# A change to a kernel

A Trainium2 kernel in Tile. Each change is traced through the code before it is run; then its result is given, and at the end why.

## The inputs

From the reference program:

~~~python
D_MODEL = 1024
BATCH = 1
SEQ = 1024
DEPTH = 1
HEAD_DIM = 64
N_HEADS_DIL = 8
N_HEADS_SB = 8
D_DIL = N_HEADS_DIL * HEAD_DIM
D_SB = N_HEADS_SB * HEAD_DIM
D_MIX = D_DIL + D_SB
DILATION_PATTERNS = ((128, 1), (512, 4), (2048, 16))
SB_BLOCK = 128
N_GROUPS = 4
EXPERTS_PER_GROUP = 8
N_EXPERTS = N_GROUPS * EXPERTS_PER_GROUP
TOP_K = 2
D_FF_EXPERT = D_MODEL // 2
MOE_BLOCK = 128
NORM_EPS = 1e-6
kernel_name = "hymba_dilated_stickbreak_hmoe_block"
_drawn_inputs = setup_inputs
def setup_inputs(seed: int = 0) -> dict:
    key = jax.random.key(seed)
    ks = jax.random.split(key, 16)
    d = D_MODEL
    def nrm(k, shape, std):
        return jax.random.normal(k, shape, jnp.float32) * std
    return {
        "x": nrm(ks[0], (BATCH, SEQ, d), 1.0),
        "c": nrm(ks[1], (BATCH, d), 1.0),
        "w_ada": nrm(ks[2], (DEPTH, d, 6 * d), 0.5 * d ** -0.5),
        "b_ada": nrm(ks[3], (DEPTH, 6 * d), 0.02),
        "g_mix": 1.0 + nrm(ks[4], (DEPTH, d), 0.02),
        "w_in": nrm(ks[5], (DEPTH, d, 3 * D_MIX), d ** -0.5),
        "g_dil_out": 1.0 + nrm(ks[6], (DEPTH, D_DIL), 0.02),
        "g_sb_out": 1.0 + nrm(ks[7], (DEPTH, D_SB), 0.02),
        "w_out": nrm(ks[8], (DEPTH, D_MIX, d), D_MIX ** -0.5),
        "g_ffn": 1.0 + nrm(ks[9], (DEPTH, d), 0.02),
        "w_group": nrm(ks[10], (DEPTH, d, N_GROUPS), d ** -0.5),
        "w_expert": nrm(ks[11], (DEPTH, d, N_EXPERTS), d ** -0.5),
        "w_gate": nrm(ks[12], (DEPTH, N_EXPERTS, d, D_FF_EXPERT), d ** -0.5),
        "w_up": nrm(ks[13], (DEPTH, N_EXPERTS, d, D_FF_EXPERT), d ** -0.5),
        "w_down": nrm(ks[14], (DEPTH, N_EXPERTS, D_FF_EXPERT, d), D_FF_EXPERT ** -0.5),
        "g_final": 1.0 + nrm(ks[15], (d,), 0.02),
    }
def setup_inputs(seed=0):
    import zlib
    import numpy as np
    out = dict(_drawn_inputs(seed))
    spreads = {}
    factors = {'g_mix': 6.093, 'g_dil_out': 8.0, 'g_sb_out': 8.0, 'g_ffn': 6.319, 'g_final': 2.863}
    for name, (base, spread) in spreads.items():
        noise = np.random.default_rng([zlib.crc32(name.encode()), seed]).standard_normal(out[name].shape)
        drawn = base * np.exp(spread * noise) if base else spread * noise
        out[name] = __import__('jax').numpy.asarray(drawn.astype(out[name].dtype))
    for name, factor in factors.items():
        out[name] = (out[name] * factor).astype(out[name].dtype)
    return out
~~~

## The kernel

This version passes the check below. Parts that the changes do not touch are left out, as marked.

~~~python
import numpy as np
import concourse.bass as bass
import concourse.bacc as bacc
import concourse.tile as tile
from concourse import mybir
from concourse.bass_utils import run_bass_kernel_spmd
F32 = mybir.dt.float32
F32R = mybir.dt.float32r
BF16 = mybir.dt.bfloat16
I32 = mybir.dt.int32
U32 = mybir.dt.uint32
AF = mybir.ActivationFunctionType
ALU = mybir.AluOpType
AX = mybir.AxisListType
PSUM = bass.MemoryType.PSUM
DRAM = bass.MemoryType.DRAM
T = 1024
D = 1024
KT = 8
NE = 32
CAP = 96
EPS = 1e-6
NSLOT = 49
ROW = 1028
BIG = 1.0e30
L7 = 3
OSP = 24
LDS = [10, 11, 12, 13, 14, 15, 18, 24, 30, 36, 36]
PACE = 3
VADD = 2
XA, TA, DA = 6, 4, 5
LLX = 36
SLX = 4
LT = 24
PLO = ()
class Units:
    def __init__(self, items=()):
        self.items = [i if isinstance(i, tuple) else (i, 1, None) for i in items]
        self.total = sum(i[1] for i in self.items)
        self.spent = 0
    def upto(self, frac):
        while self.items and self.spent + self.items[0][1] / 2 <= frac * self.total:
            fn, cost, ready = self.items[0]
            if ready is not None and not ready():
                return
            self.items.pop(0)
            self.spent += cost
            fn()
    def take(self, n):
        for _ in range(n):
            fn, cost, _ = self.items.pop(0)
            self.spent += cost
            fn()
    def rest(self):
        self.take(len(self.items))
def build(nc, tc, I, out, cap=CAP):
    from contextlib import ExitStack
    ctx = ExitStack()
    pool = lambda name, bufs, **kw: ctx.enter_context(tc.tile_pool(name=name, bufs=bufs, **kw))
    cp = pool("const", 1)
# ... lines 61 to 65 left out
    V, A, G, PE = nc.vector, nc.scalar, nc.gpsimd, nc.tensor
    GATE = [0]
    def load(dst, src):
        d = nc.sync.dma_start(dst, src)
        if not GATE[0]:
            return
        queue_after(d, act_now())
    def act_now():
        return next(i for i in reversed(nc.cur_bb.bb.instructions) if i.engine == mybir.EngineType.Activation)
    def queue_after(d, ins):
        tc.add_manual_dep(d.ins, ins.name, mybir.DependencyInfo(
            mybir.DependencyClass.Sync, mybir.DependencyReason.DATA), reason="order of transfers")
    def slot(name, dt=F32):
        return up.tile([128, ROW], dt, name=name, tag="u")[:, :1024]
    def bank(name, shape=(128, 512)):
        return pB.tile(list(shape), F32, name=name, tag="b")
    def wide(name):
        return pS.tile([128, 1024], F32, name=name, tag="S")
    def f32(ap):
        return ap.bitcast(F32)
    ident = cp.tile([128, 128], F32, name="ident")
    identb = cp.tile([128, 128], BF16, name="identb")
    negb = cp.tile([128, 128], BF16, name="negb")
    trib = cp.tile([128, 128], BF16, name="trib")
    onesb = cp.tile([128, 128], BF16, name="onesb")
    ones = cp.tile([128, 128], F32, name="ones")
    iot = cp.tile([128, NE], F32, name="iot")
    tid = cp.tile([128, KT], I32, name="tid")
    cols = cp.tile([128, 80], F32, name="cols")
    wr = cp.tile([128, KT, 36], F32, name="wr")
    eps = cp.tile([128, 1], F32, name="eps")
# ... lines 97 to 101 left out
    modc = cp.tile([128, 48], F32, name="modc")
    amix = cp.tile([128, KT], F32, name="amix")
    affn = cp.tile([128, KT], F32, name="affn")
# ... lines 105 to 107 left out
    def rsqrt(dst, ss, n, scale):
        t = sp.tile([128, 4, n], F32, name="rs", tag="rs%d" % n)
        v, h, u, q = (t[:, i] for i in range(4))
        V.tensor_scalar(v, ss, scale, EPS, op0=ALU.mult, op1=ALU.add)
        V.tensor_scalar(q.bitcast(I32), v.bitcast(I32), -0.5, 1597463007.0, op0=ALU.mult, op1=ALU.add)
        V.tensor_scalar(h, v, -0.5, None, op0=ALU.mult)
        for i in range(3):
            if n == 1:
                V.scalar_tensor_tensor(u, q, h, q, op0=ALU.mult, op1=ALU.mult)
            else:
                V.tensor_mul(u, q, q)
                V.tensor_mul(u, u, h)
            V.scalar_tensor_tensor(dst if i == 2 else q, u, 1.5, q, op0=ALU.add, op1=ALU.mult)
# ... lines 121 to 131 left out
    def ada(v, k):
        w = slot(f"wada{v}_{k}")
        r = v * 1024 + k * 128
        load(w, I["w_adaT"][r:r + 128, :])
        return w
    def ada_red(w, v, k):
        V.tensor_tensor_reduce(w, w, sc, op0=ALU.mult, op1=ALU.add, scale=1.0, scalar=0.0,
                               accum_out=modc[:, v * 8 + k:v * 8 + k + 1])
    def load_wqk(i):
        raw = slot(f"wqk{i}")
        load(raw, I["wqk"][i])
        return raw
    def load_wv(m, s):
        raw = slot(f"wv{m}_{s}")
        load(raw, I["wv"][m, :, s * 1024:(s + 1) * 1024])
        return raw
# ... lines 148 to 160 left out
    for tt in range(KT):
        PE.matmul(ssx[:, tt:tt + 1], sq[0][:, tt * 128:(tt + 1) * 128], ones[:, 0:1], start=True, stop=True)
    def mod_k(k):
        ada_red(wa[k][0], 1, k)
        ada_red(wa[k][1], 0, k)
        V.tensor_add(mod3[:, 0:2, k], mod3[:, 0:2, k], bad3[:, 0:2, k])
        V.scalar_tensor_tensor(amix[:, k:k + 1], modc[:, 8 + k:9 + k], 1.0, g_mix[:, k:k + 1],
                               op0=ALU.add, op1=ALU.mult)
    mod_k(0)
    rx = cp.tile([128, KT], F32, name="rx")
# ... lines 171 to 189 left out
    acc = dp.tile([T, D], F32, name="acc")
    rows = dp.tile([4, 1024], F32, name="rows")
    def ada_units():
        us = []
        st = {}
        def fetch(v, k):
            st[v, k] = ada(v, k)
        def red(v, k):
            ada_red(st[v, k], v, k)
# ... lines 199 to 201 left out
        def fin():
            V.tensor_add(modc[:, 16:48], modc[:, 16:48], b_ada[:, 16:48])
            V.scalar_tensor_tensor(affn, modc[:, 32:40], 1.0, g_ffn, op0=ALU.add, op1=ALU.mult)
            for i, src in enumerate((modc[:, 16:24], affn, modc[:, 24:32], modc[:, 40:48])):
                nc.sync.dma_start(rows[i].rearrange("(k p) -> p k", p=128), src)
        us.append(fin)
        return us
    def split(raw, name, hi=A, lo=V):
        h = slot(name + "h", F32R)
        l = slot(name + "l", F32R)
        (A.copy if hi is A else hi.tensor_copy)(h, raw)
        lo.tensor_sub(l, raw, f32(h))
        return h, l
    QK = {}
    def qk_alloc(p, which):
        if which == 0:
            QK[p] = dict(sa=slot(f"sa{p}", F32R), sb=slot(f"sb{p}", F32R))
        else:
            QK[p].update(ka=slot(f"ka{p}", F32R), kb=slot(f"kb{p}", F32R), kl=slot(f"kl{p}", F32R))
# ... lines 221 to 235 left out
        st = {}
        def fetch(which):
            st["raw", which] = load_wqk(2 * p + which)
        def prep(which):
            hi, lo = split(st.pop(("raw", which)), f"w{which}{p}")
            st[which] = (hi.rearrange("p (k c) -> p k c", k=KT), lo.rearrange("p (k c) -> p k c", k=KT))
# ... lines 242 to 260 left out
    VV = {}
    def v_units(m):
        st = {}
        def fetch():
            for s in (0, 1):
                st["raw", s] = load_wv(m, s)
        def prep():
            for s in (0, 1):
                hi, lo = split(st.pop(("raw", s)), f"wv{m}_{s}", hi=V)
                st["h", s] = hi.rearrange("p (k c) -> p k c", k=4)
                st["l", s] = lo.rearrange("p (k c) -> p k c", k=4)
# ... lines 272 to 286 left out
    oT_dram = dp.tile([4, 128, 4, 256], F32, name="oT_dram")
# ... lines 288 to 290 left out
    S, P, PT = {}, {}, {}
    def info(s):
        p, i = divmod(s, 16)
        if p == KT - 1:
            return p, 2 * (3 - i // 4) + i % 4 // 2, i % 2, False
        return p, i // 2, i % 2, p < 4
    def load_bias(p):
        for hd in (0, 1):
            Bt[p, hd] = slot(f"B{p}_{hd}")
            load(Bt[p, hd], I["bias"][2 * p + hd])
    def qk(s_):
        p, qb, hd, dil = info(s_)
        t = QK[p]
        L = T - 128 * qb
# ... lines 305 to 309 left out
        for c0 in range(0, L, 512):
# ... lines 311 to 316 left out
            if not last:
                PE.matmul(s[:, 0:128], identb, negb, start=False, stop=True)
    def soft_a(s_):
        p, qb, hd, dil = info(s_)
        L = T - 128 * qb
        s = S.pop(s_)[:, :L]
        e = slot(f"P{s_}")
        P[s_] = [e]
        if dil:
            e = e[:, :L]
            st = sp.tile([128, 4], F32, name=f"st{s_}", tag="st", bufs=4)
            V.tensor_tensor_reduce(e, s, Bt[p, hd][:, :L], op0=ALU.add, op1=ALU.min, scale=-0.125,
                                   scalar=BIG, accum_out=st[:, 0:1])
            A.activation(e, e, AF.Exp, bias=st[:, 0:1], scale=-1.0, accum_out=st[:, 2:3])
            P[s_].append(st)
        else:
            k = slot(f"K{s_}")
            A.activation(k[:, :L], s, AF.Sigmoid, scale=-0.125)
            A.activation(e[:, :L], s, AF.Sigmoid, scale=0.125)
            P[s_].append(k)
    def soft_b(s_):
        p, qb, hd, dil = info(s_)
        L = T - 128 * qb
        b, k = P[s_]
        if dil:
            V.reciprocal(k[:, 3:4], k[:, 2:3])
            V.tensor_scalar_mul(b[:, :L], b[:, :L], k[:, 3:4])
        else:
            V.tensor_tensor_scan(k[:, :L], k[:, :L], k[:, :L], 1.0, op0=ALU.mult, op1=ALU.bypass)
            V.tensor_mul(b[:, 1:L], b[:, 1:L], k[:, 0:L - 1])
    def trans(s_):
# ... lines 348 to 350 left out
        if qo == 0:
            PT[p, g, hd] = [slot(f"PT{s_}_{x}").rearrange("p (j q) -> p j q", j=4)
                            for x in range((nj + 3) // 4)]
        e = P.pop(s_)[0]
        for x in range((nj + 3) // 4):
            j0, j1 = max(4 * x, qo), min(4 * x + 4, nj)
# ... lines 357 to 362 left out
            if dil or (s_ + x) % 4 == 0:
                A.activation(dst, tp[:, j0 - 4 * x:j1 - 4 * x, :], AF.Copy)
            else:
                V.tensor_copy(dst, tp[:, j0 - 4 * x:j1 - 4 * x, :])
    def pv(p, g):
        nj = KT - 2 * g
        ps = bank(f"o{p}_{g}", (128, 256))
# ... lines 370 to 377 left out
        order = list(range(1, nj)) + [0]
        pt = [PT.pop((p, g, hd)) for hd in (0, 1)]
        for n, jl in enumerate(order):
            j = 2 * g + jl
            w = 256 if jl else 128
            for hd in (0, 1):
                c = (p % 2) * 128 + hd * 64
                PE.matmul(ps[hd * 64:hd * 64 + 64, 0:w], VV[p // 2][j // 4][:, j % 4, c:c + 64],
                          pt[hd][jl // 4][:, jl % 4, 0:w],
                          start=(n == 0), stop=(n == nj - 1))
        A.activation(dst, ps, AF.Copy)
        squares(p, g, dst)
        if p == 7:
            split_o(1, g, OG.pop(g), slice(3, 4))()
        elif p < 4 and g == 3:
            nc.sync.dma_start(oT_dram.rearrange("g r i q -> r i g q")[:, p], OT.pop(p))
    def squares(p, g, src):
        grp = p // 4
        if p % 4 == 0 and grp not in osum:
            osum[grp] = slot(f"osum{grp}").rearrange("p (g q) -> p g q", g=4)
        if p % 4 == 0:
            G.tensor_mul(osum[grp][:, g], src, src)
        else:
            sq = sp.tile([128, 256], F32, name=f"osq{p}_{g}", tag="osq", bufs=1)
            G.tensor_mul(sq, src, src)
            G.tensor_add(osum[grp][:, g], osum[grp][:, g], sq)
    for grp in (0, 1):
        r_out[grp] = cp.tile([128, KT], F32, name=f"r_out{grp}")
    def norm_tiles(grp, t0, t1):
        ss = bank(f"sso{grp}_{t0}", (128, KT))
        for tt in range(t0, t1):
            PE.matmul(ss[:, tt:tt + 1], osum[grp][:, tt // 2, tt % 2 * 128:tt % 2 * 128 + 128], ones[:, 0:1],
                      start=True, stop=True)
        rsqrt(r_out[grp][:, t0:t1], ss[:, t0:t1], t1 - t0, 1.0 / 512)
    bc = {}
    WO, OS, X1 = {}, {}, {}
    def load_bc(i, name):
        bc[name] = slot("bc_" + name)
        load(bc[name], rows[i:i + 1, :].broadcast_to([128, 1024]))
    def load_wo(k):
        WO[k] = slot(f"wo{k}")
        load(WO[k], I["w_out"][k * 128:(k + 1) * 128, :])
    def gate_wo(k, eng):
        eng.tensor_mul(WO[k], WO[k], bc["gate"])
    def split_wo(k):
        raw = WO[k]
        hi, lo = WO[k] = (slot(f"wo{k}h", F32R), slot(f"wo{k}l", F32R))
        A.activation(hi, raw, AF.Copy, scale=g_out[:, k:k + 1])
        return lambda: V.scalar_tensor_tensor(lo, raw, g_out[:, k:k + 1], f32(hi), op0=ALU.mult, op1=ALU.subtract)
    OS = {}
    def load_o(g):
        OT["d", g] = slot(f"oTr{g}").rearrange("p (i q) -> p i q", i=4)
        load(OT["d", g], oT_dram[g])
    def split_o(grp, g, raw, part=slice(0, 4)):
        if (grp, g) not in OS:
            OS[grp, g] = tuple(slot(f"o{grp}{g}{n}", F32R).rearrange("p (i q) -> p i q", i=4) for n in "hl")
        hi, lo = OS[grp, g]
        A.activation(hi[:, part], raw[:, part], AF.Copy)
        return lambda: V.tensor_sub(lo[:, part], raw[:, part], f32(hi[:, part]))
    def load_x1(tt, src):
        X1[tt] = slot(f"x1_{tt}")
        load(X1[tt], src[tt * 128:tt * 128 + 128, :])
    def out_mm(grp, tt, h):
        g, c = tt // 2, slice(tt % 2 * 128, tt % 2 * 128 + 128)
        n = slice(h * 512, h * 512 + 512)
        o = bank(f"op{grp}_{tt}_{h}")
        oh, ol = OS[grp, g]
        for i in range(4):
            wh, wl = WO[grp * 4 + i]
            PE.matmul(o, oh[:, i, c], wh[:, n], start=(i == 0), stop=False)
            PE.matmul(o, oh[:, i, c], wl[:, n], start=False, stop=False)
            PE.matmul(o, ol[:, i, c], wh[:, n], start=False, stop=(i == 3))
        if grp == 1 and tt % 2 == 0 and h == 0:
            norm_tiles(1, tt, tt + 2)
        V.scalar_tensor_tensor(X1[tt][:, n], o, r_out[grp][:, tt:tt + 1], X1[tt][:, n],
                               op0=ALU.mult, op1=ALU.add)
    def x1_store(tt):
        nc.sync.dma_start(acc[tt * 128:tt * 128 + 128, :], X1.pop(tt))
    TL = [6, 7, 4, 5, 2, 3, 0, 1]
    def out_units():
        us = []
        put = lambda f, cost=0: us.append((f, cost, None))
        low = {}
        def start():
            GATE[0] = 1
            load_bc(0, "gate")
            for k in range(4):
                load_wo(k)
            load_o(3)
            load_o(2)
            for tt in TL[:2]:
                load_x1(tt, I["x"])
        def wsplit(k):
            low["w", k] = split_wo(k)
        def osplit(g):
            low["o", g] = split_o(0, g, OT.pop(("d", g)))
        put(start)
        put(lambda: None, 2)
        put(lambda: gate_wo(0, V))
        put(lambda: gate_wo(1, G))
        put(lambda: osplit(3))
        put(lambda: (wsplit(0), gate_wo(2, V)), 1)
        put(lambda: (low.pop(("o", 3))(), low.pop(("w", 0))(), wsplit(1), gate_wo(3, G)), 1)
        put(lambda: (low.pop(("w", 1))(), wsplit(2)), 1)
        put(lambda: (low.pop(("w", 2))(), wsplit(3)), 1)
        put(lambda: low.pop(("w", 3))())
        for n, tt in enumerate(TL):
            k, g = 4 + n // 2, tt // 2
# ... lines 486 to 497 left out
            if n % 2 == 0:
                if g > 0:
                    put(lambda g=g: low.pop(("o", g - 1))())
                if k > 4:
                    put(lambda k=k: low.pop(("w", k - 1))())
            else:
                put(lambda k=k: wsplit(k))
            put(lambda t=tt: x1_store(t))
        put(lambda: low.pop(("w", 7))())
        return us
    h2d = dp.tile([T, ROW], F32, name="h2d")
    lst = dp.tile([cap * NE, 1], I32, name="lst")
    ini = cp.tile([cap, NE], I32, name="ini")
    G.memset(ini, 4095)
    nc.sync.dma_start(lst.rearrange("(s e) c -> s (e c)", e=NE), ini)
    csum = cp.tile([128, NE], BF16, name="csum")
    G.memset(csum, 0.0)
    wov = cp.tile([128, NE, KT], F32, name="wov")
    lg8s = [cp.tile([128, 8], F32, name=f"lg8_{i}") for i in (0, 1)]
    for t8 in lg8s:
        G.memset(t8, -BIG)
    R = {}
    scat = []
    def small(tt, shape, name, dt=F32):
        return sp.tile([128] + list(shape), dt, name=f"{name}{tt}", tag=name)
    def route0(tt):
        h2 = H2.pop(tt)
        h2T = slot(f"h2T_{tt}")
        for x in (0, 1):
            tp = bank(f"h2p{tt}_{x}")
            for i in range(4):
                k = 4 * x + i
                PE.transpose(tp[:, i * 128:(i + 1) * 128], h2[:, k * 128:(k + 1) * 128], ident)
            A.activation(h2T[:, x * 512:(x + 1) * 512], tp, AF.Copy)
        R[tt] = h2T
    def logits(tt):
        h2T = R[tt]
        lt = bank(f"lt{tt}", (36, 128))
        for k in range(KT):
            PE.matmul(lt, wr[:, k, :], h2T[:, k * 128:(k + 1) * 128], start=(k == 0), stop=(k == KT - 1))
        lts = h2T[:36, 0:128]
        A.activation(lts, lt, AF.Copy)
        R[tt] = lts
    def route1(tt):
# ... lines 542 to 547 left out
        V.max(out=mg, in_=lg8)
        V.max_index(ig, mg, lg8)
        V.tensor_copy(igf, ig[:, 0:1])
        pen, lge = z([4], "pen"), z([NE], "lge")
        V.tensor_scalar(pen, iot[:, 0:4], igf, -BIG, op0=ALU.not_equal, op1=ALU.mult)
        V.tensor_tensor(lge.rearrange("p (g e) -> p g e", g=4), lp[:, 4:36].rearrange("p (g e) -> p g e", g=4),
                        pen.unsqueeze(2).broadcast_to([128, 4, 8]), op=ALU.add)
        me, ie, ief = z([8], "me"), z([8], "ie", U32), z([2], "ief")
        V.max(out=me, in_=lge)
        V.max_index(ie, me, lge)
        V.tensor_copy(ief, ie[:, 0:2])
        o1, o2, cc = z([NE], "o1"), z([NE], "o2"), z([NE], "cc", BF16)
        V.tensor_scalar(o1, iot, ief[:, 0:1], None, op0=ALU.is_equal)
        V.scalar_tensor_tensor(cc, iot, ief[:, 1:2], o1, op0=ALU.is_equal, op1=ALU.add)
        V.tensor_scalar(o2, iot, ief[:, 1:2], None, op0=ALU.is_equal)
        nm, eg, sg, e2 = z([2], "nm"), z([4], "eg"), z([1], "sg"), z([1], "e2")
        G.tensor_scalar(nm[:, 0:1], mg[:, 0:1], -1.0, None, op0=ALU.mult)
        G.tensor_scalar(nm[:, 1:2], me[:, 0:1], -1.0, None, op0=ALU.mult)
        A.activation(eg, lg8[:, 0:4], AF.Exp, bias=nm[:, 0:1], scale=1.0, accum_out=sg)
        A.activation(e2, me[:, 1:2], AF.Exp, bias=nm[:, 1:2], scale=1.0)
        R[tt] = dict(o1=o1, o2=o2, cc=cc, ief=ief, sg=sg, e2=e2)
    def route2(tt):
        z = lambda *a: small(tt, *a)
        r = R[tt]
        o1, o2, cc, ief = r["o1"], r["o2"], r["cc"], r["ief"]
        rp = bank(f"rk{tt}", (128, NE))
        PE.matmul(rp, trib, cc, start=True, stop=False)
        PE.matmul(rp, onesb, csum, start=False, stop=True)
        rk, j1 = z([2], "rk"), z([NE], "j1")
        V.tensor_tensor_reduce(j1, o1, rp, op0=ALU.mult, op1=ALU.add, scale=1.0, scalar=0.0,
                               accum_out=rk[:, 0:1])
        V.tensor_tensor_reduce(j1, o2, rp, op0=ALU.mult, op1=ALU.add, scale=1.0, scalar=0.0,
                               accum_out=rk[:, 1:2])
        ov, ds_, di = z([2], "ov"), z([2], "ds"), z([2], "di", I32)
        V.tensor_scalar(ov, rk, float(cap), 1.0e6, op0=ALU.is_ge, op1=ALU.mult)
        V.scalar_tensor_tensor(ds_, rk, float(NE), ief, op0=ALU.mult, op1=ALU.add)
        V.tensor_add(di, ds_, ov)
        V.tensor_add(csum, csum, cc)
        for c in (0, 1):
            g = G.indirect_dma_start(out=lst[:], out_offset=bass.IndirectOffsetOnAxis(ap=di[:, c:c + 1], axis=0),
                                     in_=tid[:, tt:tt + 1], in_offset=None, bounds_check=cap * NE - 1,
                                     oob_is_err=False)
            for p in scat:
                tc.declare_no_dep(g.ins, p, reason="each place is taken once")
            scat.append(g.ins)
        r["rk"] = rk
    def route3(tt):
        z = lambda *a: small(tt, *a)
        r = R.pop(tt)
        sg, e2, ief, rk = r["sg"], r["e2"], r["ief"], r["rk"]
        den, w, ext = z([1], "den"), z([2], "w"), z([4], "ext")
# ... lines 599 to 605 left out
        V.tensor_copy(ext[:, 3:4], ief[:, 1:2])
        nc.sync.dma_start(h2d[tt * 128:tt * 128 + 128, 1024:ROW], ext)
        ov, j1 = z([2], "ovw"), z([NE], "j2")
        G.tensor_scalar(ov, rk, float(cap), None, op0=ALU.is_ge)
        G.tensor_mul(ov, ov, w)
        G.tensor_scalar(j1, r["o1"], ov[:, 0:1], None, op0=ALU.mult)
        G.tensor_scalar(wov[:, :, tt], r["o2"], ov[:, 1:2], None, op0=ALU.mult)
        G.tensor_add(wov[:, :, tt], wov[:, :, tt], j1)
    H2 = {}
    def norm2(tt):
        c = slice(tt * 128, tt * 128 + 128)
        x1 = X1.pop(tt)
        nc.sync.dma_start(acc[c, :], x1)
        h2 = slot(f"h2_{tt}")
        ss2 = sp.tile([128, 2], F32, name=f"ss2_{tt}", tag="ss2")
        r2 = sp.tile([128, 1], F32, name=f"r2_{tt}", tag="r2")
        for h in (0, 1):
            n = slice(h * 512, h * 512 + 512)
            A.activation(h2[:, n], x1[:, n], AF.Square, accum_out=ss2[:, h:h + 1])
        H2[tt] = (x1, h2, ss2, r2)
    def norm2b(tt, late):
        c = slice(tt * 128, tt * 128 + 128)
        x1, h2, ss2, r2 = H2[tt]
        V.tensor_add(ss2[:, 0:1], ss2[:, 0:1], ss2[:, 1:2])
        rsqrt(r2, ss2[:, 0:1], 1, 1.0 / D)
        for h in (0, 1):
            n = slice(h * 512, h * 512 + 512)
            V.scalar_tensor_tensor(h2[:, n], x1[:, n], r2, bc["a"][:, n], op0=ALU.mult, op1=ALU.mult)
            (V if late or h < VADD else G).tensor_add(h2[:, n], h2[:, n], bc["sh"][:, n])
        nc.sync.dma_start(h2d[c, 0:1024], h2)
        H2[tt] = h2
    EW, ES, XE, ST = {}, {}, {}, {}
    fetched = []
    order = [("G", 0, k) for k in range(KT)]
    order.insert(XA, ("X", 1, 0))
    for e in range(NE):
        nxt = [("G", e + 1, k) for k in range(KT)] if e + 1 < NE else []
        if e + 2 < NE:
            nxt.insert(XA, ("X", e + 2, 0))
        order += nxt[:TA] + [("T", e, 0)] + nxt[TA:DA] + [("D", e, f) for f in range(4)] + [("Y", e, 0)] + nxt[DA:]
    wseq = [o for o in order if o[0] in "GD"]
    wpos = {o: n for n, o in enumerate(wseq)}
    loaded, splitted, after = [0], [0], [None]
    def load_to(n):
        while loaded[0] < min(n, len(wseq)):
            kind, e, i = wseq[loaded[0]]
            c = i if kind == "G" else KT + i
            w = slot(f"ew{e}_{c}")
            d = nc.sync.dma_start(w, I["we"][e, :, c * 1024:(c + 1) * 1024])
            if after[0] is None:
                queue_after(d, act_now())
                if len(fetched) >= PACE:
                    queue_after(d, fetched[-PACE])
                fetched.append(d.ins)
            else:
                queue_after(d, after[0])
            EW[kind, e, i] = w
            loaded[0] += 1
    def split_to(n):
        while splitted[0] < min(n, len(wseq)):
            o = wseq[splitted[0]]
            ES[o] = split(EW.pop(o), "es%s%d_%d" % o, lo=G if splitted[0] % 12 in PLO else V)
            splitted[0] += 1
    PRE = [0]
    def end_units():
        p0 = lambda f: (f, 0, None)
        us = [p0(lambda: (load_bc(1, "a"), load_bc(2, "sh"), load_x1(TL[0], acc), load_x1(TL[1], acc)))]
        for n in range(KT + 3):
            rdy = (lambda g=TL[n] // 2: g in ready) if n < KT else None
            if n < KT:
                us.append((lambda t=TL[n]: out_mm(1, t, 0), 2, rdy))
                if n + 2 < KT:
                    us.append(p0(lambda t=TL[n + 2]: load_x1(t, acc)))
            if 1 <= n <= KT:
                us.append(p0(lambda t=TL[n - 1], n=n: norm2b(t, n >= KT - 1)))
            if 2 <= n < KT + 2:
                us.append((lambda t=TL[n - 2]: logits(t), 1, None))
            if n < KT:
                us.append((lambda t=TL[n]: (out_mm(1, t, 1), norm2(t)), 2, None))
            if 2 <= n < KT + 2:
                us.append(p0(lambda t=TL[n - 2]: route1(t)))
            if 1 <= n <= KT:
                us.append((lambda t=TL[n - 1]: route0(t), 0.5, None))
            if n >= 3:
                us.append(p0(lambda t=TL[n - 3]: route2(t)))
                us.append(p0(lambda t=TL[n - 3]: route3(t)))
            us.append(p0(lambda n=n: load_to(LOADS[n])))
        return us
    LOADS = LDS
    jobs = {0: qk_units(1), 1: qk_units(2) + v_units(1), 2: qk_units(3), 3: qk_units(4) + v_units(2),
# ... lines 696 to 709 left out
    for k in range(KT):
# ... lines 711 to 713 left out
        V.tensor_scalar(xT[k], xT[k], amix[:, k:k + 1], modc[:, k:k + 1], op0=ALU.mult, op1=ALU.add)
        A.activation(a, xT[k], AF.Copy)
        if k + 1 < KT:
            mod_k(k + 1)
# ... lines 718 to 726 left out
        for i in (0, 1):
            hi, lo = wsp[i]
            for half in (0, 1):
                c = slice(half * 512, half * 512 + 512)
                ps = pw[i][:, c]
                PE.matmul(ps, hi[:, k, :], a[:, c], start=(k == 0), stop=False)
                PE.matmul(ps, lo[:, k, :], a[:, c], start=False, stop=False)
                PE.matmul(ps, hi[:, k, :], b[:, c], start=False, stop=(k == KT - 1))
        wh, wl = (w[:, k % 4] for w in wsp[2 + k // 4])
        for tt in range(KT):
            c = slice(tt * 128, tt * 128 + 128)
            ps = pb[tt // 2][:, (tt % 2) * 256:(tt % 2) * 256 + 256]
            PE.matmul(ps, a[:, c], wh, start=(k == 0 and tt % 2 == 0), stop=False)
            PE.matmul(ps, a[:, c], wl, start=False, stop=False)
            PE.matmul(ps, b[:, c], wh, start=False, stop=(k == KT - 1 and tt % 2 == 1))
    au = ada_units()
    for i, u in enumerate(au):
        work[i // 11].insert(3 * (i % 11) + 2, u)
    ou = out_units()
    OSPLIT = OSP
    work[6] += ou[:OSPLIT]
    work[7] = ou[OSPLIT:] + end_units()
    nc.sync.dma_start(wr, I["wr"])
    cst = slot("cst")
    nc.sync.dma_start(cst[:, 0:256], I["masks"])
    V.tensor_copy(negb, cst[:, 0:128])
    V.tensor_copy(trib, cst[:, 128:256])
    V.tensor_copy(identb, ident)
    G.iota(iot, pattern=[[1, NE]], base=0, channel_multiplier=0, allow_small_or_imprecise_dtypes=True)
    G.iota(tid, pattern=[[128, KT]], base=0, channel_multiplier=1)
    VV[0] = [slot(f"v0_{s_}").rearrange("p (t c) -> p t c", t=4) for s_ in (0, 1)]
    for i in range(4):
        (V.tensor_copy if i % 2 else A.copy)(VV[0][i // 2][:, 2 * (i % 2):2 * (i % 2) + 2],
                                             pb[i].rearrange("p (t c) -> p t c", t=2))
    for which in (0, 1):
        qk_alloc(0, which)
        for half in (0, 1):
            c = slice(half * 512, half * 512 + 512)
            qk_evac(0, which, c, pw[which][:, c])
    units = Units(work[0])
    units.take(5)
    NS = 128
    LAG = 2
    pend, last, fresh, late = list(range(NS)), [], set(), []
    for s_ in range(NS + L7 + 1):
        if s_ < NS:
            p, i = divmod(s_, 16)
            wgt = [0.35 + (T - 128 * info(16 * p + j)[1]) / 1024 for j in range(16)]
            tot = sum(wgt)
            if i == 0 and p:
                units.rest()
                units = Units(work[p])
            if i == 0 and p < 3:
                load_bias(p + 1)
            qk(s_)
# ... lines 782 to 792 left out
        for t in todo:
            trans(t)
            pend.remove(t)
            pp, qb, hd, dil = info(t)
            if pp == 7 and qb % 2 == 1 and hd == 0:
                late.append(split_o(1, qb // 2, OG[qb // 2], slice(0, 3)))
        if s_ < NS:
            units.upto(sum(wgt[:i + 1]) / tot)
        else:
            units.upto(1.0)
        for t in last:
            pp, qb, hd, dil = info(t)
            if qb % 2 == 1 and hd == 1:
                pv(pp, qb // 2)
                if pp == 7:
                    fresh.add(qb // 2)
        last = todo
        if s_ == 64 + 8:
            norm_tiles(0, 0, KT)
    ready.update(fresh)
    units.rest()
    load_bc(3, "gate2")
    ls = cp.tile([cap, NE], I32, name="ls")
    G.dma_start(ls, lst.rearrange("(s e) c -> s (e c)", e=NE))
    def load_x(e):
        xe = up.tile([128, ROW], F32, name=f"xe{e}", tag="u")
        G.memset(xe[:cap], 0.0)
        g = G.indirect_dma_start(out=xe[:cap], out_offset=None, in_=h2d[:],
                                 in_offset=bass.IndirectOffsetOnAxis(ap=ls[:, e:e + 1], axis=0),
                                 bounds_check=T - 1, oob_is_err=False)
        XE[e] = xe
        if e == 1:
            after[0] = g.ins
    def xpose(e):
        xe = XE.pop(e)
        xh, xl = slot(f"xh{e}", F32R), slot(f"xl{e}", F32R)
        xh = xh[:, :KT * cap].rearrange("p (k t) -> p k t", k=KT)
        xl = xl[:, :KT * cap].rearrange("p (k t) -> p k t", k=KT)
        for s in (0, 1):
            tp = bank(f"xp{e}_{s}", (128, 4, cap))
            for i in range(4):
                k = 4 * s + i
                PE.transpose(tp[:, i, :], xe[:cap, k * 128:(k + 1) * 128], ident[:cap, :cap])
            A.activation(xh[:, 4 * s:4 * s + 4], tp, AF.Copy)
            V.tensor_sub(xl[:, 4 * s:4 * s + 4], tp, f32(xh[:, 4 * s:4 * s + 4]))
        wt = sp.tile([cap, 1], F32, name=f"wt{e}", tag="wt", bufs=3)
        G.tensor_scalar(wt, xe[:cap, 1026:1027], float(e), xe[:cap, 1025:1026], op0=ALU.is_equal, op1=ALU.mult)
        G.tensor_add(wt, wt, xe[:cap, 1024:1025])
        ST[e] = dict(xh=xh, xl=xl, wt=wt)
    def mm3(ps, ah, al, o, i, n):
        hi, lo = ES.pop(o)
        for a, w, first, last in ((ah, hi, i == 0, False), (ah, lo, False, False), (al, hi, False, i == n - 1)):
            for c in (0, 512):
                PE.matmul(ps[:cap, c:c + 512], a[:, i, :], w[:, c:c + 512], start=first, stop=last)
    def gate_up(e, k):
        st = ST[e]
        if k == 0:
            st["gu"] = wide(f"gu{e}")
        mm3(st["gu"], st["xh"], st["xl"], ("G", e, k), k, KT)
        if k == KT - 1:
            ps = st.pop("gu")
            act = slot(f"act{e}")
            A.activation(act[:cap, 0:512], ps[:cap, 0:512], AF.Silu)
            V.tensor_mul(act[:cap, 0:512], act[:cap, 0:512], ps[:cap, 512:1024])
            st["act"] = act
    def act_t(e):
        st = ST[e]
        act = st.pop("act")
        at = slot(f"at{e}", F32R)
        st["ah"] = at[:, 0:4 * cap].rearrange("p (k t) -> p k t", k=4)
        st["al"] = at[:, 512:512 + 4 * cap].rearrange("p (k t) -> p k t", k=4)
        tp = bank(f"ap{e}", (128, 4, cap))
        for f in range(4):
            PE.transpose(tp[:, f, :], act[:cap, f * 128:(f + 1) * 128], ident[:cap, :cap])
        A.activation(st["ah"], tp, AF.Copy)
        V.tensor_sub(st["al"], tp, f32(st["ah"]))
    def down(e, f):
        st = ST[e]
        if f == 0:
            st["y"] = wide(f"y{e}")
        mm3(st["y"], st["ah"], st["al"], ("D", e, f), f, 4)
    def finish(e):
        st = ST.pop(e)
        ps = st["y"]
        ys = slot(f"ys{e}")
        if e < NE - 1:
            A.activation(ys[:cap], ps[:cap], AF.Copy, scale=st["wt"])
            G.tensor_mul(ys[:cap], ys[:cap], bc["gate2"][:cap])
        else:
            yh, yl = slot("yh", F32R), slot("yl", F32R)
            for c in (slice(0, 512), slice(512, 1024)):
                V.scalar_tensor_tensor(ys[:cap, c], ps[:cap, c], st["wt"], bc["gate2"][:cap, c],
                                       op0=ALU.mult, op1=ALU.mult)
                A.activation(yh[:cap, c], ys[:cap, c], AF.Copy)
                V.tensor_sub(yl[:cap, c], ys[:cap, c], f32(yh[:cap, c]))
            ST["last"] = yh, yl
        G.indirect_dma_start(out=acc[:], out_offset=bass.IndirectOffsetOnAxis(ap=ls[:, e:e + 1], axis=0),
                             in_=ys[:cap], in_offset=None, bounds_check=T - 1, oob_is_err=False,
                             compute_op=ALU.add)
    FX = []
    def before_last():
        for tt in range(KT):
            x = slot(f"fx{tt}")
            nc.sync.dma_start(x, acc[tt * 128:tt * 128 + 128, :])
            FX.append(x)
        gf = slot("gf")
        nc.sync.dma_start(gf, I["g_final"].broadcast_to([128, 1024]))
        it, oh = slot("it"), slot("oh", F32R)
        G.iota(it, pattern=[[1, T]], base=0, channel_multiplier=0, allow_small_or_imprecise_dtypes=True)
        lf = cp.tile([cap, 1], F32, name="lf")
        V.tensor_copy(lf, ls[:, NE - 1:NE])
        V.tensor_scalar(oh[:cap], it[:cap], lf, None, op0=ALU.is_equal)
        ST["final"] = gf, oh
    LL, SL = LLX, SLX
    load_x(0)
    load_x(1)
    load_x(2)
    split_to(SL)
    xpose(0)
    for o in order:
        kind, e, i = o
        if kind in "GD":
            load_to(max(loaded[0], wpos[o] + LL - wpos[o] * LT // len(wseq)))
            split_to(wpos[o] + SL)
        if kind == "G":
            gate_up(e, i)
        elif kind == "X":
            xpose(e)
            if e + 2 < NE:
                load_x(e + 2)
        elif kind == "T":
            act_t(e)
        elif kind == "D":
            down(e, i)
        else:
            finish(e)
            if e == NE - 2:
                before_last()
    gf, oh = ST.pop("final")
    yh, yl = ST.pop("last")
    ssf = cp.tile([128, KT], F32, name="ssf")
    rf = cp.tile([128, KT], F32, name="rf")
    FY = {}
    def f_add(tt):
        x = FX[tt]
        ps = wide(f"pf{tt}")
        for w, first in ((yh, True), (yl, False)):
            for c in (slice(0, 512), slice(512, 1024)):
                PE.matmul(ps[:, c], oh[:cap, tt * 128:tt * 128 + 128], w[:cap, c], start=first, stop=not first)
        V.tensor_add(x, x, ps)
        FY[tt] = slot(f"fy{tt}")
        A.activation(FY[tt], x, AF.Square, accum_out=ssf[:, tt:tt + 1])
    def f_out(tt):
        x, y = FX[tt], FY.pop(tt)
        if tt % 2 == 0:
            V.scalar_tensor_tensor(y, x, rf[:, tt:tt + 1], gf, op0=ALU.mult, op1=ALU.mult)
        else:
            A.activation(y, x, AF.Copy, scale=rf[:, tt:tt + 1])
            G.tensor_mul(y, y, gf)
        nc.sync.dma_start(out[tt * 128:tt * 128 + 128, :], y)
    for tt in range(5):
        f_add(tt)
    rsqrt(rf[:, 0:4], ssf[:, 0:4], 4, 1.0 / D)
    f_out(0)
    f_out(1)
    f_add(5)
    f_out(2)
    f_out(3)
    f_add(6)
    f_add(7)
    rsqrt(rf[:, 4:8], ssf[:, 4:8], 4, 1.0 / D)
    for tt in range(4, 8):
        f_out(tt)
    cnt = bank("cnt", (128, NE))
    PE.matmul(cnt, onesb, csum, start=True, stop=True)
    cmax = cp.tile([128, 1], F32, name="cmax")
    cmi = cp.tile([128, 1], I32, name="cmi")
    V.reduce_max(cmax, cnt, axis=AX.X)
    V.tensor_copy(cmi, cmax)
    wovd = dp.tile([128, NE, KT], F32, name="wovd")
    rv = nc.values_load(cmi[0:1, 0:1], min_val=0, max_val=T)
    with tc.If(rv > cap):
        nc.sync.dma_start(wovd, wov)
        with tc.For_i(0, NE, 1) as e:
            ow = [slot(f"ow{c}") for c in range(12)]
            for c in range(12):
                nc.sync.dma_start(ow[c], I["we"][bass.ds(e, 1), :, c * 1024:(c + 1) * 1024].rearrange("o p c -> (o p) c"))
            wc = sp.tile([128, KT], F32, name="wc")
            nc.sync.dma_start(wc, wovd[:, bass.ds(e, 1), :].rearrange("p o t -> p (o t)"))
            for tt in range(KT):
                c = slice(tt * 128, tt * 128 + 128)
                x = slot(f"ox{tt}")
                nc.sync.dma_start(x, h2d[c, 0:1024])
                xt = slot(f"oxt{tt}")
                for s in (0, 1):
                    tp = bank(f"oxp{tt}_{s}")
                    for i in range(4):
                        k = 4 * s + i
                        PE.transpose(tp[:, i * 128:(i + 1) * 128], x[:, k * 128:(k + 1) * 128], ident)
                    V.tensor_copy(xt[:, s * 512:(s + 1) * 512], tp)
                ps = wide(f"ogu{tt}")
                for k in range(KT):
                    for o in (0, 512):
                        PE.matmul(ps[:, o:o + 512], xt[:, k * 128:(k + 1) * 128], ow[k][:, o:o + 512],
                                  start=(k == 0), stop=(k == KT - 1))
                act = slot(f"oact{tt}")
                A.activation(act[:, 0:512], ps[:, 0:512], AF.Silu)
                V.tensor_mul(act[:, 0:512], act[:, 0:512], ps[:, 512:1024])
                tp = bank(f"oap{tt}")
                for f in range(4):
                    PE.transpose(tp[:, f * 128:(f + 1) * 128], act[:, f * 128:(f + 1) * 128], ident)
                V.tensor_copy(act[:, 512:1024], tp)
                py = wide(f"oy{tt}")
                for f in range(4):
                    for o in (0, 512):
                        PE.matmul(py[:, o:o + 512], act[:, 512 + f * 128:512 + (f + 1) * 128],
                                  ow[8 + f][:, o:o + 512], start=(f == 0), stop=(f == 3))
                y = slot(f"oys{tt}")
                V.scalar_tensor_tensor(y, py, wc[:, tt:tt + 1], bc["gate2"], op0=ALU.mult, op1=ALU.mult)
                a = slot(f"oac{tt}")
                nc.sync.dma_start(a, acc[c, :])
                V.tensor_add(a, a, y)
                nc.sync.dma_start(acc[c, :], a)
        gf = slot("ogf")
        nc.sync.dma_start(gf, I["g_final"].broadcast_to([128, 1024]))
        fx = []
        for tt in range(KT):
            x = slot(f"ofx{tt}")
            nc.sync.dma_start(x, acc[tt * 128:tt * 128 + 128, :])
            fx.append(x)
        for tt in range(KT):
            x = fx[tt]
            y = slot(f"ofy{tt}")
            ss = sp.tile([128, 2], F32, name=f"ssf_{tt}", tag="ssf")
            A.activation(y, x, AF.Square, accum_out=ss[:, 0:1])
            rsqrt(ss[:, 1:2], ss[:, 0:1], 1, 1.0 / D)
            V.scalar_tensor_tensor(y, x, ss[:, 1:2], gf, op0=ALU.mult, op1=ALU.mult)
            nc.sync.dma_start(out[tt * 128:tt * 128 + 128, :], y)
    ctx.close()
def constants():
    d = np.arange(1024)[None, :] - np.arange(128)[:, None]
    mult = ((d >= 0) & (d <= 128)).astype(np.int64)
    mult += (d >= 0) & (d <= 512) & (d % 4 == 0)
    mult += (d >= 0) & (d % 16 == 0)
    lnc = np.log(np.maximum(mult, 1).astype(np.float64))
    slopes = 2.0 ** (-np.arange(1, 9, dtype=np.float64))
    bias = np.where(mult[None] > 0, 8.0 * (lnc[None] - slopes[:, None, None] * d[None]), -BIG)
    p, f = np.arange(128)[:, None], np.arange(128)[None, :]
    neg = np.where(f <= p, -float(2 ** 20), 0.0)
    tri = (p < f).astype(np.float64)
    return dict(
        bias=bias.astype(np.float32),
        masks=np.ascontiguousarray(np.concatenate([neg, tri], axis=1).astype(np.float32)),
        ident=np.eye(128, dtype=np.float32),
    )
def layout(x, c, w_ada, b_ada, g_mix, w_in, g_dil_out, g_sb_out, w_out, g_ffn,
           w_group, w_expert, w_gate, w_up, w_down, g_final):
    a = lambda v: np.asarray(v, dtype=None)
    x, c, w_ada, b_ada, g_mix, w_in = map(a, (x, c, w_ada, b_ada, g_mix, w_in))
    g_dil_out, g_sb_out, w_out, g_ffn = map(a, (g_dil_out, g_sb_out, w_out, g_ffn))
    w_group, w_expert, w_gate, w_up, w_down, g_final = map(
        a, (w_group, w_expert, w_gate, w_up, w_down, g_final))
    cc = np.ascontiguousarray
    xr = cc(x[0, ::-1])
    col = lambda v: v.reshape(-1, 128).T
# ... lines 1058 to 1067 left out
    wv = np.stack([pk(g * 1536 + 1024 + m * 256, 256) for g in (0, 1) for m in (0, 1)])
    gu = np.concatenate([w_gate[0].reshape(NE, 8, 128, 512), w_up[0].reshape(NE, 8, 128, 512)], axis=3)
    we = np.concatenate([gu.transpose(0, 2, 1, 3).reshape(NE, 128, 8192),
                         w_down[0].reshape(NE, 4, 128, 1024).transpose(0, 2, 1, 3).reshape(NE, 128, 4096)],
                        axis=2)
    wr = np.concatenate([w_group[0], w_expert[0]], axis=1).reshape(8, 128, 36).transpose(1, 0, 2)
    arrays = dict(x=xr, xT=cc(xr.T), c=cc(c.reshape(1, 1024)), w_adaT=cc(w_ada[0].T), cols=cols,
                  wqk=cc(wqk), wv=cc(wv), w_out=cc(w_out[0]), wr=cc(wr), we=cc(we),
                  g_final=cc(g_final.reshape(1, 1024)))
    arrays.update(constants())
    return arrays
def kernel(**inputs):
    arrays = layout(**inputs)
    nc = bacc.Bacc("TRN2", target_bir_lowering=False, num_devices=1)
    I = {k: nc.dram_tensor(k, v.shape, mybir.dt.from_np(v.dtype), kind="ExternalInput").ap()
         for k, v in arrays.items()}
    out = nc.dram_tensor("out", (T, D), F32, kind="ExternalOutput").ap()
    with tile.TileContext(nc) as tc:
        with tc.manual_schedule():
            build(nc, tc, I, out)
    r = run_bass_kernel_spmd(nc, [arrays], core_ids=[0])
    o = np.asarray(r.results[0]["out"])
    return np.ascontiguousarray(o[::-1]).reshape(1, T, D)
~~~

## The check

Each version is built for the chip and then run in the instruction-level simulator with its race detector on. The run must end, and the outputs must be finite and agree with the reference within bounds. A version can fail by a data race, a semaphore race, a deadlock, NaN or inf, wrong values, a read of memory that it has not written, or a refusal by the build. The simulator fills memory that was never written with NaN and refuses most reads of bytes that still belong to an earlier tile. Tile gives a tile its slot at its first write; tiles of one tag take their slots in the order in which the code first writes them, while other ready work may be reordered; a deadlock over slots is found when the kernel is built.

## Change 1, to the kernel above

~~~diff
--- before.py
+++ after.py
@@ -877,32 +877,44 @@
         ys = slot(f"ys{e}")
         if e < NE - 1:
             A.activation(ys[:cap], ps[:cap], AF.Copy, scale=st["wt"])
-            G.tensor_mul(ys[:cap], ys[:cap], bc["gate2"][:cap])
+            (G if e < NE - 2 else V).tensor_mul(ys[:cap], ys[:cap], bc["gate2"][:cap])
+            add_rows(e, ys)
         else:
-            yh, yl = slot("yh", F32R), slot("yl", F32R)
-            for c in (slice(0, 512), slice(512, 1024)):
-                V.scalar_tensor_tensor(ys[:cap, c], ps[:cap, c], st["wt"], bc["gate2"][:cap, c],
-                                       op0=ALU.mult, op1=ALU.mult)
-                A.activation(yh[:cap, c], ys[:cap, c], AF.Copy)
-                V.tensor_sub(yl[:cap, c], ys[:cap, c], f32(yh[:cap, c]))
-            ST["last"] = yh, yl
+            V.scalar_tensor_tensor(ys[:cap], ps[:cap], st["wt"], bc["gate2"][:cap], op0=ALU.mult, op1=ALU.mult)
+            V.tensor_add(XL[:cap], XL[:cap], ys[:cap])
+            f_square(KT, XL, cap)
+            ST["last"] = ys
+    def add_rows(e, ys):
         G.indirect_dma_start(out=acc[:], out_offset=bass.IndirectOffsetOnAxis(ap=ls[:, e:e + 1], axis=0),
                              in_=ys[:cap], in_offset=None, bounds_check=T - 1, oob_is_err=False,
                              compute_op=ALU.add)
-    FX = []
-    def before_last():
+    ssf = cp.tile([128, KT + 1], F32, name="ssf")
+    rf = cp.tile([128, KT + 1], F32, name="rf")
+    FX, FY = [], {}
+    def f_load():
         for tt in range(KT):
             x = slot(f"fx{tt}")
             nc.sync.dma_start(x, acc[tt * 128:tt * 128 + 128, :])
             FX.append(x)
+        G.memset(XL[:cap], 0.0)
+        G.indirect_dma_start(out=XL[:cap], out_offset=None, in_=acc[:],
+                             in_offset=bass.IndirectOffsetOnAxis(ap=ls[:, NE - 1:NE], axis=0),
+                             bounds_check=T - 1, oob_is_err=False)
+        G.memset(ssf, 1.0)
         gf = slot("gf")
         nc.sync.dma_start(gf, I["g_final"].broadcast_to([128, 1024]))
-        it, oh = slot("it"), slot("oh", F32R)
-        G.iota(it, pattern=[[1, T]], base=0, channel_multiplier=0, allow_small_or_imprecise_dtypes=True)
-        lf = cp.tile([cap, 1], F32, name="lf")
-        V.tensor_copy(lf, ls[:, NE - 1:NE])
-        V.tensor_scalar(oh[:cap], it[:cap], lf, None, op0=ALU.is_equal)
-        ST["final"] = gf, oh
+        return gf
+    def f_square(tt, x, n=128):
+        FY[tt] = slot(f"fy{tt}")
+        A.activation(FY[tt][:n], x[:n], AF.Square, accum_out=ssf[:n, tt:tt + 1])
+    def f_out(tt):
+        x, y = FX[tt], FY.pop(tt)
+        if tt % 2 == 0:
+            V.scalar_tensor_tensor(y, x, rf[:, tt:tt + 1], gf, op0=ALU.mult, op1=ALU.mult)
+        else:
+            A.activation(y, x, AF.Copy, scale=rf[:, tt:tt + 1])
+            G.tensor_mul(y, y, gf)
+        nc.sync.dma_start(out[tt * 128:tt * 128 + 128, :], y)
     LL, SL = LLX, SLX
     load_x(0)
     load_x(1)
@@ -927,42 +939,23 @@
         else:
             finish(e)
             if e == NE - 2:
-                before_last()
-    gf, oh = ST.pop("final")
-    yh, yl = ST.pop("last")
-    ssf = cp.tile([128, KT], F32, name="ssf")
-    rf = cp.tile([128, KT], F32, name="rf")
-    FY = {}
-    def f_add(tt):
-        x = FX[tt]
-        ps = wide(f"pf{tt}")
-        for w, first in ((yh, True), (yl, False)):
-            for c in (slice(0, 512), slice(512, 1024)):
-                PE.matmul(ps[:, c], oh[:cap, tt * 128:tt * 128 + 128], w[:cap, c], start=first, stop=not first)
-        V.tensor_add(x, x, ps)
-        FY[tt] = slot(f"fy{tt}")
-        A.activation(FY[tt], x, AF.Square, accum_out=ssf[:, tt:tt + 1])
-    def f_out(tt):
-        x, y = FX[tt], FY.pop(tt)
-        if tt % 2 == 0:
-            V.scalar_tensor_tensor(y, x, rf[:, tt:tt + 1], gf, op0=ALU.mult, op1=ALU.mult)
-        else:
-            A.activation(y, x, AF.Copy, scale=rf[:, tt:tt + 1])
-            G.tensor_mul(y, y, gf)
-        nc.sync.dma_start(out[tt * 128:tt * 128 + 128, :], y)
-    for tt in range(5):
-        f_add(tt)
-    rsqrt(rf[:, 0:4], ssf[:, 0:4], 4, 1.0 / D)
-    f_out(0)
-    f_out(1)
-    f_add(5)
-    f_out(2)
-    f_out(3)
-    f_add(6)
-    f_add(7)
-    rsqrt(rf[:, 4:8], ssf[:, 4:8], 4, 1.0 / D)
-    for tt in range(4, 8):
+                XL = slot("xlast")
+                gf = f_load()
+        if e == NE - 1 and kind == "D" and i == 3:
+            for tt in range(4):
+                f_square(tt, FX[tt])
+            rsqrt(rf[:, 0:4], ssf[:, 0:4], 4, 1.0 / D)
+            for tt in range(4):
+                f_out(tt)
+    for tt in range(4, KT):
+        f_square(tt, FX[tt])
+    rsqrt(rf[:, 4:9], ssf[:, 4:9], 5, 1.0 / D)
+    for tt in range(4, KT):
         f_out(tt)
+    y = FY.pop(KT)
+    V.scalar_tensor_tensor(y[:cap], XL[:cap], rf[:cap, KT:KT + 1], gf[:cap], op0=ALU.mult, op1=ALU.mult)
+    G.indirect_dma_start(out=out[:], out_offset=bass.IndirectOffsetOnAxis(ap=ls[:, NE - 1:NE], axis=0),
+                         in_=y[:cap], in_offset=None, bounds_check=T - 1, oob_is_err=False)
     cnt = bank("cnt", (128, NE))
     PE.matmul(cnt, onesb, csum, start=True, stop=True)
     cmax = cp.tile([128, 1], F32, name="cmax")
@@ -972,6 +965,7 @@
     wovd = dp.tile([128, NE, KT], F32, name="wovd")
     rv = nc.values_load(cmi[0:1, 0:1], min_val=0, max_val=T)
     with tc.If(rv > cap):
+        add_rows(NE - 1, ST.pop("last"))
         nc.sync.dma_start(wovd, wov)
         with tc.For_i(0, NE, 1) as e:
             ow = [slot(f"ow{c}") for c in range(12)]
@@ -979,11 +973,11 @@
                 nc.sync.dma_start(ow[c], I["we"][bass.ds(e, 1), :, c * 1024:(c + 1) * 1024].rearrange("o p c -> (o p) c"))
             wc = sp.tile([128, KT], F32, name="wc")
             nc.sync.dma_start(wc, wovd[:, bass.ds(e, 1), :].rearrange("p o t -> p (o t)"))
+            work2 = [[slot(f"o{n}{i}") for n in ("x", "xt", "act", "ys", "ac")] for i in (0, 1)]
             for tt in range(KT):
                 c = slice(tt * 128, tt * 128 + 128)
-                x = slot(f"ox{tt}")
+                x, xt, act, y, a = work2[tt % 2]
                 nc.sync.dma_start(x, h2d[c, 0:1024])
-                xt = slot(f"oxt{tt}")
                 for s in (0, 1):
                     tp = bank(f"oxp{tt}_{s}")
                     for i in range(4):
@@ -995,7 +989,6 @@
                     for o in (0, 512):
                         PE.matmul(ps[:, o:o + 512], xt[:, k * 128:(k + 1) * 128], ow[k][:, o:o + 512],
                                   start=(k == 0), stop=(k == KT - 1))
-                act = slot(f"oact{tt}")
                 A.activation(act[:, 0:512], ps[:, 0:512], AF.Silu)
                 V.tensor_mul(act[:, 0:512], act[:, 0:512], ps[:, 512:1024])
                 tp = bank(f"oap{tt}")
@@ -1007,9 +1000,7 @@
                     for o in (0, 512):
                         PE.matmul(py[:, o:o + 512], act[:, 512 + f * 128:512 + (f + 1) * 128],
                                   ow[8 + f][:, o:o + 512], start=(f == 0), stop=(f == 3))
-                y = slot(f"oys{tt}")
                 V.scalar_tensor_tensor(y, py, wc[:, tt:tt + 1], bc["gate2"], op0=ALU.mult, op1=ALU.mult)
-                a = slot(f"oac{tt}")
                 nc.sync.dma_start(a, acc[c, :])
                 V.tensor_add(a, a, y)
                 nc.sync.dma_start(acc[c, :], a)
~~~

### Trace

1. The hunks, in order.
- `finish`: expert 30's gate multiply moves to VectorE. Expert 31 no longer splits into `yh`, `yl`. It adds `ys` into the new `XL`, squares `XL` and keeps `ys` in `ST["last"]`. The accumulating scatter becomes `add_rows`, called for `e < 31`.
- `ssf`, `rf` grow to `[128, 9]`. `f_load` loads `FX` from `acc`, zeroes `XL`, gathers `acc` rows into it by `ls[:, 31:32]`, sets `ssf` to 1.0 and loads `gf`. `it`, `oh`, `lf` go. `f_square` is new and `f_out` moves up.
- Tail: `f_add` and the PSUM tiles `pf{tt}` go. Tiles 0 to 3 finish after `("D", 31, 3)`, tiles 4 to 7 after the loop. `rsqrt` runs with `n = 5` (tag `rs5`). An indirect scatter into `out` is new.
- `If` body: `add_rows(NE - 1, ST.pop("last"))` comes first, and ten `work2` slots of tag `u` replace forty per-tile slots.

2. Order at the end of `order`. For `e = 30`: `nxt[:TA]` is G31 k0 to k3, then T30, G31 k4, D30 f0 to f3, Y30, G31 k5 to k7. For `e = 31`: T31, D31 f0 to f3, Y31. Are `XL` and `gf` bound before use? Y30 runs `XL = slot("xlast")` and `gf = f_load()`. The first `f_out` is at D31 f3 and `finish(31)` is at Y31, both later. The new `if e == NE - 1 and kind == "D" and i == 3` fires once, after `down(31, 3)`. `FY` gets keys 0 to 3 (popped at once), 8 from `finish(31)`, then 4 to 7, and `FY.pop(KT)` takes 8.

3. Are the values right without overflow? At Y30 `add_rows(30, ys)` is traced before `f_load`, so `acc` holds the residual plus experts 0 to 30. `acc` is a pool tile (`dp.tile`), so Tile orders the eight loads and the gather behind that scatter. Tokens outside expert 31 are complete in `FX[tt]`. For expert 31's tokens, row s of `XL` is `acc[ls[s, 31]]`, and `V.tensor_add(XL[:cap], XL[:cap], ys[:cap])` adds row s of the expert output, gathered by the same index. The normalised row is right, provided its write to `out` lands after the incomplete row that `f_out` stores for the same token. Step 7 takes that up.

4. Unwritten bytes and NaN.
- Empty places hold 4095, above `bounds_check=T - 1`, so the gather skips them, and `G.memset(XL[:cap], 0.0)` has written those rows.
- `ys` for them comes from zeroed `xe` rows, with `wt` 0, so it is 0. The sum of squares is 0, `EPS` keeps `rsqrt` finite, and the scatter skips them.
- `ssf[:96, 8]` is written by `f_square(KT, XL, cap)`. `rsqrt(rf[:, 4:9], ssf[:, 4:9], 5, ...)` reads 128 partitions, and partitions 96 to 127 of column 8 come from `G.memset(ssf, 1.0)`.
- Should `accum_out` add to the old 1.0, the sum over 1024 squares of order one would shift by about a thousandth. The passing version wrote unwritten `ssf` through the same operand and stayed finite, which shows that it overwrites.
- `FY[8]` is written and read on `[:cap]` only.

5. Operand legality. `V.scalar_tensor_tensor(ys[:cap], ps[:cap], st["wt"], bc["gate2"][:cap], ...)` has one PSUM tensor input, now 1024 fp32 over two banks. The Trainium skill, "Advanced Engine Details and Errata", states that trn2 can read several banks in one instruction. All SBUF inputs start at partition 0, so none start in different quadrants. GpSimd touches only SBUF and DRAM. Row widths match: `XL` is a 1024-column view against 1024-column `acc` and `out`. The `rs5` tile is 4 × 5 × 4 = 80 bytes a partition per buffer.

6. Slots of tag `u`, `NSLOT = 49` (the pool line is left out). After Y30 the live set is 8 `FX`, `XL`, `gf`, `gate2`, `xh31`, `xl31`, which makes 13. Weights: `wseq` has 384 entries, and at position 380 the lookahead is 36 − 380·24//384 = 36 − 23 = 13, so at most about 13 raw plus 8 to 10 split slots. With `act`, `at`, `ys` and four `fy` the total stays near 42. The old version held `it` and `oh` there instead of `XL`. In the `If`: 12 `ow`, 10 `work2`, `gate2` and the kept `ys31` are 24. Afterwards `ogf`, 8 `ofx` and 8 `ofy` add 17, giving 41 even if nothing were released. No cycle over slots forms.

7. The new scatter into `out`. `f_out` issues `nc.sync.dma_start(out[tt * 128:tt * 128 + 128, :], y)` for all 128 rows of each tile, expert 31's tokens included. Then `G.indirect_dma_start(out=out[:], ...)` writes those same rows from the GpSimd queue. What orders the scatter after the eight stores?
- Through SBUF, the scatter waits for `FY[8]`, written by the last VectorE instruction, and for `ls`. That instruction follows `f_out(6)`'s multiply on VectorE and reads `XL`, `rf`, `gf`. It touches no `FY[0..7]` slot, so it does not wait for any store to complete.
- On GpSimd, the scatter follows `G.tensor_mul(y, y, gf)` of tile 7, which is also what releases tile 7's store. The two DMAs would start at nearly the same time.
- The Trainium skill, "DMA: Bandwidth & Descriptors", states that nothing orders DMAs across engines except a wait on the first one's completion semaphore.
- So the order rests wholly on Tile drawing a write-after-write edge on `out`, which is `nc.dram_tensor(..., kind="ExternalOutput").ap()` and not a pool tile.
- The printed code bears on this. Tile records read and write history per instruction, and it does so for indirect DMAs, since `route2` needs `tc.declare_no_dep` to remove the edges between scatters into `lst`. Here the static pattern `out[:]` covers every stored row, and no `declare_no_dep` is set. `lst` is a pool tile, however, so this does not prove the edge for `out`. The passing version wrote `out` twice only across the `If` boundary, a unit scheduled apart. The Trainium skill does not say how such a tensor is tracked.
- With the edge, the scatter lands last and the values are right. Without it, this is a DRAM race on every run in which expert 31 has a token.

8. Overflow path. `add_rows(31, ys)` inside the `If` brings `acc` to the state the old version reached outside it. `ys31` is not changed after `finish(31)`, since `tensor_add` only reads it. Its accumulate reads and writes `acc` after the `FX` loads and the gather, ordered through the tile. `work2[tt % 2]`: tiles 0, 2, 4, 6 share set 0. Each tile writes `x`, `xt`, both halves of `act`, `y` and `a` before reading them, and reuse is write-after-read on tracked tiles. The closing part rewrites all of `out`.

9. Removed waits. Outside the `If`, nothing reads `acc` after Y30, so dropping expert 31's accumulate there removes no needed order. The `pf` tiles freed PSUM only.

10. Weighing. Steps 2 to 6, 8 and 9 close on printed lines. No fault is certain. The riskiest new access is the scatter into `out`. What closes it is the operand `out=out[:]`, overlapping all eight stores with no `declare_no_dep`, under Tile's write-after-write tracking. The forecast is a pass, with a data race on `out` as the failure to expect if that tracking does not reach the external tensor.

Verdict before the run: it passes the check (chance of passing: 66 in 100).

### Result

The version passed the check.

## Why change 1 passed

A near version deadlocked:

~~~text
DeadlockException: Deadlock detected!
Tile ow0_13023 (needed by I-13011, BassTileLoopBlock from kernel.py::970) is waiting for a slot of tag 'u' of pool 'u' (bufs=49); only 2 of that tag's slots are held (by bc_gate2_6978, ys31_12945), but this control-flow block can't start until as many are free as its body uses.
If the tiles on a line above must be live at the same time, raise bufs= for their tag or give some of them another tag.
  line 1079, in kernel: with tile.TileContext(nc) as tc:
~~~

From that version to this one:

~~~diff
--- before.py
+++ after.py
@@ -974,9 +974,9 @@
             wc = sp.tile([128, KT], F32, name="wc")
             nc.sync.dma_start(wc, wovd[:, bass.ds(e, 1), :].rearrange("p o t -> p (o t)"))
+            work2 = [[slot(f"o{n}{i}") for n in ("x", "xt", "act", "ys", "ac")] for i in (0, 1)]
             for tt in range(KT):
                 c = slice(tt * 128, tt * 128 + 128)
-                x = slot(f"ox{tt}")
+                x, xt, act, y, a = work2[tt % 2]
                 nc.sync.dma_start(x, h2d[c, 0:1024])
-                xt = slot(f"oxt{tt}")
                 for s in (0, 1):
                     tp = bank(f"oxp{tt}_{s}")
@@ -990,5 +990,4 @@
                         PE.matmul(ps[:, o:o + 512], xt[:, k * 128:(k + 1) * 128], ow[k][:, o:o + 512],
                                   start=(k == 0), stop=(k == KT - 1))
-                act = slot(f"oact{tt}")
                 A.activation(act[:, 0:512], ps[:, 0:512], AF.Silu)
                 V.tensor_mul(act[:, 0:512], act[:, 0:512], ps[:, 512:1024])
@@ -1002,7 +1001,5 @@
                         PE.matmul(py[:, o:o + 512], act[:, 512 + f * 128:512 + (f + 1) * 128],
                                   ow[8 + f][:, o:o + 512], start=(f == 0), stop=(f == 3))
-                y = slot(f"oys{tt}")
                 V.scalar_tensor_tensor(y, py, wc[:, tt:tt + 1], bc["gate2"], op0=ALU.mult, op1=ALU.mult)
-                a = slot(f"oac{tt}")
                 nc.sync.dma_start(a, acc[c, :])
                 V.tensor_add(a, a, y)
~~~

The weakest place is the slot count of tag `u` at `tc.For_i(0, NE, 1)`. The change moves expert 31's accumulate into the `If` with `add_rows(NE - 1, ST.pop("last"))`, so `ys31` keeps a slot next to `bc_gate2`.

The deciding rule comes from the message: the block "can't start until as many are free as its body uses". With `bufs=49` and two slots held, 47 are free.

The near version's body names 12 `ow` tiles plus five per tile (`ox`, `oxt`, `oact`, `oys`, `oac`) for 8 tiles, so 12 + 40 = 52. `ow0_13023` never got a slot. The build stopped there, so no program existed.

The line `work2 = [[slot(f"o{n}{i}") ...] for i in (0, 1)]` cuts the body to 12 + 10 = 22 tiles, well inside 47. Each `work2` tile is rewritten before it is read.

The kernel before the change had the same 52 names and built. It likely held only `bc_gate2`, which left 48 free. The body's need is therefore likely 48 rather than 52, a number that no run prints.

The second risk is the scatter with `out=out[:]` over rows that `f_out` has stored. It gave right values and no race report in the simulator. On the chip: not run.

The trace in hindsight. Step 6 closed the risk that the near run exposes, with 12 + 10 + 2 = 24 of 49. It did not see that `work2` was required, and step 10 ranked the scatter higher.

Step 6 overcounts with "about 13 raw" and "near 42". `load_to` stops at 384 and `split_to(376 + 4)` has run by Y30, so 4 raw weights remain (380 to 383).

Step 6 rested on the left-out pool line, and the message confirms `bufs=49`. Step 7 rested on a guess that Tile orders writes to `out`. The pass shows right values and no race report in this simulator run, which fits that edge, but no message prints the edge. No run shows whether the `If` branch of step 8 executed.

To carry over. When a change keeps a tile alive into a block that contains a `tc.For_i`, count the slots of its tag still held at loop entry. Compare the free remainder with the tiles of that tag in the loop body, even if the loop itself built before. The count of names can exceed the need, since the kernel before the change built with 52 names and 49 slots.
